# A change to a kernel

A Trainium2 kernel in Tile. Each change is traced through the code before it is run; then its result is given, and at the end why.

## The inputs

From the reference program:

~~~python
D_MODEL = 1024
BATCH = 1
SEQ = 2048
DEPTH = 1
CHUNK = 64
D_MIX = D_MODEL
D_A = D_MIX // 2
D_B = D_MIX - D_A
A_HEADS = 4
A_BLOCK = 128
A_HEAD_DIM = D_A // A_HEADS
B_HEADS = 4
B_DK = D_B // 2
B_DV = D_B
B_HEAD_K = B_DK // B_HEADS
B_HEAD_V = B_DV // B_HEADS
B_GATE_RANK = 16
B_GATE_TAU = 16.0
D_FF = 4 * D_MODEL
D_IN = 2 * D_A + 2 * B_DK + 2 * B_DV + B_GATE_RANK
EPS = 1e-6
kernel_name = "hybrid_gmlp_gla_sqrelu_sandwich"
_drawn_inputs = setup_inputs
def setup_inputs(seed: int = 0) -> dict:
    key = jax.random.key(seed)
    ks = jax.random.split(key, 20)
    n = jax.random.normal
    def gain(k, d):
        return 1.0 + 0.05 * n(k, (DEPTH, d), jnp.float32)
    return {
        "x": n(ks[0], (BATCH, SEQ, D_MODEL), jnp.float32),
        "pre_mix_g": gain(ks[1], D_MODEL),
        "w_in": n(ks[2], (DEPTH, D_MODEL, D_IN), jnp.float32) * D_MODEL ** -0.5,
        "gmlp_ln_g": gain(ks[3], D_A),
        "gmlp_ln_b": 0.02 * n(ks[4], (DEPTH, D_A), jnp.float32),
        "gmlp_ws": n(ks[5], (DEPTH, A_HEADS, A_BLOCK, A_BLOCK), jnp.float32) * A_BLOCK ** -0.5,
        "gmlp_bs": 1.0 + 0.1 * n(ks[6], (DEPTH, A_HEADS, A_BLOCK), jnp.float32),
        "gmlp_out_g": gain(ks[7], D_A),
        "gla_gate_w": n(ks[8], (DEPTH, B_GATE_RANK, B_DK), jnp.float32) * B_GATE_RANK ** -0.5,
        "gla_gate_b": 0.5 * n(ks[9], (DEPTH, B_DK), jnp.float32),
        "gla_out_g": gain(ks[10], B_DV),
        "w_out": n(ks[11], (DEPTH, D_MIX, D_MODEL), jnp.float32) * D_MIX ** -0.5,
        "post_mix_g": gain(ks[12], D_MODEL),
        "pre_ff_g": gain(ks[13], D_MODEL),
        "w_ff1": n(ks[14], (DEPTH, D_MODEL, D_FF), jnp.float32) * D_MODEL ** -0.5,
        "w_ff2": n(ks[15], (DEPTH, D_FF, D_MODEL), jnp.float32) * D_FF ** -0.5,
        "post_ff_g": gain(ks[16], D_MODEL),
    }
def setup_inputs(seed=0):
    import zlib
    import numpy as np
    out = dict(_drawn_inputs(seed))
    spreads = {}
    factors = {'gmlp_ln_g': 10.357,
     'gmlp_ln_b': 25.083,
     'gla_out_g': 2.869,
     'gmlp_bs': 3.854,
     'gmlp_out_g': 2.971}
    for name, (base, spread) in spreads.items():
        noise = np.random.default_rng([zlib.crc32(name.encode()), seed]).standard_normal(out[name].shape)
        drawn = base * np.exp(spread * noise) if base else spread * noise
        out[name] = __import__('jax').numpy.asarray(drawn.astype(out[name].dtype))
    for name, factor in factors.items():
        out[name] = (out[name] * factor).astype(out[name].dtype)
    return out
~~~

## The kernel

This version passes the check below.

~~~python
from contextlib import ExitStack
import numpy as np
import concourse.bass as bass
import concourse.tile as tile
from concourse import mybir
from concourse._compat import with_exitstack
F32 = mybir.dt.float32
F32R = mybir.dt.float32r
U32 = mybir.dt.uint32
AF = mybir.ActivationFunctionType
ALU = mybir.AluOpType
PSUM = bass.MemoryType.PSUM
DRAM = bass.MemoryType.DRAM
P = 128
D = 1024
S = 2048
KT = D // P
DFF = 4 * D
EPS = 1e-6
TB = 512
NB = S // TB
TPB = TB // P
NT = S // P
HALF = 1024
NH = S // HALF
TPH = HALF // P
FG = 4
NBIG = 40
NW = 6
NG = DFF // (P * FG)
GROUPS = {
    "vb": [(1536, 512)],
    "q": [(1024, 256), (2560, 16)],
    "k": [(1280, 256)],
    "g": [(2048, 512)],
    "v": [(512, 512)],
    "u": [(0, 512)],
}
def run_together(main, jobs, width=2, rate=1):
    active = []
    turn = 0
    for todo in main:
        for _ in range(rate if todo is None else todo):
            while len(active) < width and jobs:
                active.append(jobs.pop(0)())
            if not active:
                break
            turn %= len(active)
            if next(active[turn], "end") == "end":
                active.pop(turn)
            else:
                turn += 1
@with_exitstack
def trunk(
    ctx: ExitStack, tc, x, xt, pre_mix_g, w_in, ln_g, ln_b, wst, bst, out_g, gate_w, gate_b,
    w_out, post_mix_g, pre_ff_g, w1, w2, post_ff_g, tri, sel, mask, ident_in, out,
):
    nc = tc.nc
    v, a, pe, pool, dma = nc.vector, nc.scalar, nc.tensor, nc.gpsimd, nc.sync
    ctx.enter_context(tc.manual_schedule(engines={mybir.EngineType.PE}))
    cst = ctx.enter_context(tc.tile_pool(name="cst", bufs=1))
    big = ctx.enter_context(tc.tile_pool(name="big", bufs=NBIG))
    dram = ctx.enter_context(tc.tile_pool(name="dram", bufs=1, space=DRAM))
    ps = ctx.enter_context(tc.tile_pool(name="ps", bufs=4, space=PSUM))
    outp = ctx.enter_context(ExitStack())
    wp = outp.enter_context(tc.tile_pool(name="wp", bufs=1, reuse_waits="tile"))
    mixp = ctx.enter_context(ExitStack())
    mix = mixp.enter_context(tc.tile_pool(name="mix", bufs=1, side="right", reuse_waits="tile"))
    h_d = [dram.tile([P, D], F32, name=f"h_d{i}") for i in range(NT)]
    ht_d = [dram.tile([P, KT, TB], F32, name=f"ht_d{b}") for b in range(NB)]
    mhalf = cst.tile([P, 4], F32, name="mhalf")
    v.memset(mhalf, -0.5)
    gpre = cst.tile([P, KT], F32, name="gpre")
    dma.dma_start(gpre, pre_mix_g)
    ident = cst.tile([P, P], F32, name="ident")
    outg = cst.tile([P, KT], F32, name="outg")
    fgt = cst.tile([P, KT], F32, name="fgt")
    def slot(name, dt=F32):
        return big.tile([P, 512], dt, name=name, tag="big")
    def split_lo(out_lo, src, hi):
        v.tensor_tensor(out_lo, src, hi.bitcast(F32), ALU.subtract)
    def mm3(ps, ahi, alo, bhi, blo, start, stop):
        pe.matmul(ps, ahi, blo, start=start, stop=False)
        pe.matmul(ps, ahi, bhi, start=False, stop=False)
        pe.matmul(ps, alo, bhi, start=False, stop=stop)
    def bank(name, tag="mx"):
        return ps.tile([P, 512], F32, name=name, tag=tag)
    def rsqrt(small, ss, n, scale, name):
        r = small.tile([P, n], F32, name=f"rs_{name}", tag="rs", bufs=6)
        v.tensor_scalar(r, ss, scale, EPS, ALU.mult, ALU.add)
        pool.tensor_tensor(r, r, mhalf[:, :n], ALU.pow)
        return r
    lng = mix.tile([P, 512], F32, name="lng")
    lnb = mix.tile([P, 512], F32, name="lnb")
    gw = mix.tile([16, 256], F32, name="gw")
    gb = mix.tile([P, 256], F32, name="gb")
    wt = mix.tile([P, 512], F32, name="wt")
    bs = mix.tile([P, 4], F32, name="bs")
    msk = mix.tile([P, P], U32, name="msk")
    trif = mix.tile([P, 260], F32, name="trif")
    trir = mix.tile([P, 260], F32R, name="trir")
    stm = [mix.tile([P, 512], F32, name=f"stm{i}") for i in range(2)]
    qtm = [mix.tile([P, 512], F32, name=f"qtm{i}") for i in range(2)]
    pg = wp.tile([P, D], F32, name="pg")
    def consts():
        dma.dma_start(ident, ident_in)
        dma.dma_start(gw, gate_w)
        dma.dma_start(gb, gate_b.partition_broadcast(P))
        dma.dma_start(msk, mask)
        dma.dma_start(trif[:, 0:256], tri)
        dma.dma_start(trif[:, 256:258], sel)
        dma.dma_start(lng, ln_g.partition_broadcast(P))
        dma.dma_start(lnb, ln_b.partition_broadcast(P))
        dma.dma_start(wt, wst)
        dma.dma_start(bs, bst)
        dma.dma_start(outg, out_g)
        dma.dma_start(fgt, pre_ff_g)
        dma.dma_start(pg, post_mix_g.partition_broadcast(P))
        v.tensor_copy(trir[:, 0:258], trif[:, 0:258])
        v.memset(wt.rearrange("p (h i) -> p h i", h=4)[64:P, :, 0:64], 0.0)
        for s in stm + qtm:
            v.memset(s, 0.0)
    def stage(name):
        return wp.tile([P, 512], F32, name=name, tag="ws", bufs=4)
    def load_y(b, k):
        xs = stage(f"xt_{b}_{k}")
        dma.dma_start(xs, xt[k * P:(k + 1) * P, b * TB:(b + 1) * TB])
        hi, lo = slot(f"yh_{b}_{k}", F32R), slot(f"yl_{b}_{k}", F32R)
        a.activation(hi, xs, AF.Copy, scale=gpre[:, k:k + 1])
        v.scalar_tensor_tensor(lo, xs, gpre[:, k:k + 1], hi.bitcast(F32), ALU.mult, ALU.subtract)
        return hi, lo
    def load_w(name, src, cols, k, gain=None):
        st = stage(f"ws_{name}_{k}")
        at = 0
        for c0, c in cols:
            dma.dma_start(st[:, at:at + c], src[k * P:(k + 1) * P, c0:c0 + c])
            at += c
        hi = wp.tile([P, 512], F32R, name=f"wh_{name}_{k}", tag="wh", bufs=NW)
        lo = wp.tile([P, 512], F32R, name=f"wl_{name}_{k}", tag="wl", bufs=NW)
        hi, lo, st = hi[:, :at], lo[:, :at], st[:, :at]
        if gain is None:
            a.copy(hi, st)
            split_lo(lo, st, hi)
        else:
            a.activation(hi, st, AF.Copy, scale=gain)
            v.scalar_tensor_tensor(lo, st, gain, hi.bitcast(F32), ALU.mult, ALU.subtract)
        return hi, lo
    def product(name, ks, lhs, rhs, evac, todo=None):
        pss = None
        for k in ks:
            wh, wl = rhs(k)
            lh = [lhs(k, t) for t in range(TPB)]
            if pss is None:
                pss = [bank(f"pp_{name}_{t}", "mm") for t in range(TPB)]
            for t in range(TPB):
                mm3(pss[t][:, :wh.shape[-1]], *lh[t], wh, wl, k == ks[0], k == ks[-1])
            if k == ks[-1]:
                for t in range(TPB):
                    evac(t, pss[t][:, :wh.shape[-1]])
            yield todo
    def stats_x(b):
        ss = mix.tile([P, TPB], F32, name=f"ssx{b}", tag="ssx", bufs=2)
        for t in range(TPB):
            xr = wp.tile([P, D], F32, name=f"xr_{b}_{t}", tag="xr", bufs=2)
            i = b * TPB + t
            dma.dma_start(xr, x[i * P:(i + 1) * P, :])
            a.activation(xr, xr, AF.Square, accum_out=ss[:, t:t + 1])
        r = mix.tile([P, TPB], F32, name=f"rx{b}", tag="rx", bufs=2)
        v.tensor_scalar(r, ss, 1.0 / D, EPS, ALU.mult, ALU.add)
        pool.tensor_tensor(r, r, mhalf[:, :TPB], ALU.pow)
        return r
    z = {}
    ab = {}
    state = None
    def put(i, src, part):
        pt = bank(f"pt{i}_{part}")
        for k in range(4):
            pe.transpose(pt[:, k * P:(k + 1) * P], src[:, k * P:(k + 1) * P], ident)
        hi, lo = slot(f"abh{i}_{part}", F32R), slot(f"abl{i}_{part}", F32R)
        a.copy(hi, pt)
        split_lo(lo, pt, hi)
        ab[i, part] = (hi, lo)
    def gla(i):
        nonlocal state
        qlr, kk, vb, sg = z.pop(("q", i)), z.pop(("k", i)), z.pop(("vb", i)), z.pop(("g", i))
        p0 = bank(f"lt{i}")
        pe.transpose(p0[0:16, 0:P], qlr[:, 256:272], ident)
        lrt = mix.tile([16, P], F32, name=f"lrt{i}", tag="lrt", bufs=2)
        v.tensor_copy(lrt, p0[0:16, 0:P])
        yield
        p1 = bank(f"gt{i}")
        pe.matmul(p1[:, 0:256], lrt, gw, start=True, stop=True)
        xs = mix.tile([P, 256], F32, name=f"xs{i}", tag="xs", bufs=2)
        v.tensor_tensor(xs, p1[:, 0:256], gb, ALU.add)
        e = mix.tile([P, 256], F32, name=f"e{i}", tag="e", bufs=2)
        a.activation(e, xs, AF.Abs)
        a.activation(e, e, AF.Exp, scale=-1.0)
        a.activation(e, e, AF.Ln, bias=1.0)
        v.scalar_tensor_tensor(xs, xs, 0.0, e, ALU.min, ALU.subtract)
        lah = mix.tile([P, 256], F32R, name=f"lah{i}", tag="lah", bufs=2)
        lal = mix.tile([P, 256], F32R, name=f"lal{i}", tag="lal", bufs=2)
        v.tensor_copy(lah, xs)
        split_lo(lal, xs, lah)
        yield
        p2 = bank(f"cm{i}")
        for n, m in ((0, 0), (256, P)):
            pe.matmul(p2[:, n:n + 256], trir[:, m:m + P], lal, start=True, stop=False)
            pe.matmul(p2[:, n:n + 256], trir[:, m:m + P], lah, start=False, stop=True)
        p3 = bank(f"dc{i}")
        for hf in range(2):
            sl = slice(hf * P, (hf + 1) * P)
            pe.matmul(p3[:, 2 * hf:2 * hf + 2], lal[:, sl], trir[:, 256:258], start=True, stop=False)
            pe.matmul(p3[:, 2 * hf:2 * hf + 2], lah[:, sl], trir[:, 256:258], start=False, stop=True)
        e1 = mix.tile([P, 256], F32, name=f"e1_{i}", tag="e1", bufs=1)
        e2 = mix.tile([P, 256], F32, name=f"e2_{i}", tag="e2", bufs=1)
        e3 = mix.tile([P, 256], F32, name=f"e3_{i}", tag="e3", bufs=1)
        dec = mix.tile([P, 4], F32, name=f"dec{i}", tag="dec", bufs=3)
        a.activation(e1, p2[:, 0:256], AF.Exp)
        a.activation(e2, p2[:, 0:256], AF.Exp, scale=-1.0)
        a.activation(e3, p2[:, 256:512], AF.Exp)
        a.activation(dec, p3[:, 0:4], AF.Exp)
        qe = mix.tile([P, 256], F32, name=f"qe{i}", tag="qe", bufs=2)
        ke = mix.tile([P, 256], F32, name=f"ke{i}", tag="ke", bufs=2)
        kd = mix.tile([P, 256], F32, name=f"kd{i}", tag="kd", bufs=2)
        v.scalar_tensor_tensor(qe, qlr[:, 0:256], 0.125, e1, ALU.mult, ALU.mult)
        v.tensor_tensor(ke, kk, e2, ALU.mult)
        pool.tensor_tensor(kd, kk, e3, ALU.mult)
        yield
        p4 = bank(f"qk{i}")
        for n in range(2):
            pe.transpose(p4[:, n * P:(n + 1) * P], qe[:, n * P:(n + 1) * P], ident)
            pe.transpose(p4[:, 256 + n * P:256 + (n + 1) * P], ke[:, n * P:(n + 1) * P], ident)
        kt = mix.tile([P, 256], F32, name=f"kt{i}", tag="kt", bufs=2)
        a.copy(kt, p4[:, 256:512])
        qt = qtm[i % 2]
        qv = qt.rearrange("p (f h i) -> p f h i", f=2, h=2)
        pv = p4[:, 0:256].rearrange("p (f i) -> p f i", f=2)
        a.copy(qv[0:64, :, 0, :], pv[0:64])
        v.tensor_copy(qv[64:P, :, 1, :], pv[64:P])
        yield
        p5 = bank(f"sc{i}")
        for hf in range(2):
            sl = slice(hf * 256, (hf + 1) * 256)
            pe.matmul(p5[:, sl], kt[:, hf * P:(hf + 1) * P], qt[:, sl], start=True, stop=True)
        sm = stm[i % 2]
        v.copy_predicated(
            sm.rearrange("p (h i) -> p h i", h=4), msk.unsqueeze(1).broadcast_to([P, 4, P]),
            p5.rearrange("p (h i) -> p h i", h=4),
        )
        before = state
        if before is not None:
            sp = mix.tile([P, 256], F32, name=f"sp{i}", tag="sp", bufs=2)
            for hf in range(2):
                v.tensor_scalar(sp[:, hf * P:(hf + 1) * P], before[:, hf * P:(hf + 1) * P],
                                dec[:, 2 * hf:2 * hf + 1], None, ALU.mult)
        if i < NT - 1:
            p7 = bank(f"up{i}")
            for h in range(4):
                p0h, hf = (h % 2) * 64, h // 2
                pe.matmul(p7[p0h:p0h + 64, hf * P:(hf + 1) * P], kd[:, h * 64:(h + 1) * 64],
                          vb[:, h * P:(h + 1) * P], start=True, stop=True)
            state = mix.tile([P, 256], F32, name=f"st{i}", tag="st", bufs=2)
            for hf in range(2):
                sl = slice(hf * P, (hf + 1) * P)
                if before is None:
                    v.tensor_copy(state[:, sl], p7[:, sl])
                else:
                    v.scalar_tensor_tensor(state[:, sl], before[:, sl], dec[:, 2 * hf + 1:2 * hf + 2],
                                           p7[:, sl], ALU.mult, ALU.add)
        yield
        p6 = bank(f"o{i}")
        for h in range(4):
            hs, hf = slice(h * P, (h + 1) * P), h // 2
            pe.matmul(p6[:, hs], sm[:, hs], vb[:, hs], start=True, stop=before is None)
            if before is not None:
                pe.matmul(p6[:, hs], qt[:, hs], sp[:, hf * P:(hf + 1) * P], start=False, stop=True)
        ss = mix.tile([P, 4], F32, name=f"sso{i}", tag="sso", bufs=2)
        for h in range(4):
            a.activation(jk(i, h), p6[:, h * P:(h + 1) * P], AF.Square,
                         accum_out=ss[:, h:h + 1])
        r = rsqrt(mix, ss, 4, 1.0 / P, f"o{i}")
        for h in range(4):
            hs = slice(h * P, (h + 1) * P)
            v.scalar_tensor_tensor(sg[:, hs], p6[:, hs], r[:, h:h + 1], sg[:, hs], ALU.mult, ALU.mult)
        yield
        put(i, sg, 1)
    def jk(i, h):
        return mix.tile([P, P], F32, name=f"jo{i}_{h}", tag="jo", bufs=1)
    def gmlp(i):
        u, vv = z.pop(("u", i)), z.pop(("v", i))
        st = mix.tile([P, 6], F32, name=f"bn{i}", tag="bn", bufs=2)
        v.bn_stats(st, vv)
        mv = mix.tile([P, 2], F32, name=f"mv{i}", tag="mv", bufs=2)
        v.bn_aggr(mv, st)
        r = rsqrt(mix, mv[:, 1:2], 1, 1.0, f"v{i}")
        v.scalar_tensor_tensor(vv, vv, mv[:, 0:1], lng, ALU.subtract, ALU.mult)
        v.scalar_tensor_tensor(vv, vv, r, lnb, ALU.mult, ALU.add)
        yield
        p0 = bank(f"mixd{i}")
        for h in range(4):
            hs = slice(h * P, (h + 1) * P)
            pe.matmul(p0[:, hs], wt[:, hs], vv[:, hs], start=True, stop=True)
        for h in range(4):
            hs = slice(h * P, (h + 1) * P)
            v.scalar_tensor_tensor(u[:, hs], p0[:, hs], bs[:, h:h + 1], u[:, hs], ALU.add, ALU.mult)
        ss = mix.tile([P, 1], F32, name=f"ssa{i}", tag="ssa", bufs=2)
        a.activation(vv, u, AF.Square, accum_out=ss)
        r = rsqrt(mix, ss, 1, 1.0 / 512, f"a{i}")
        v.tensor_scalar(u, u, r, None, ALU.mult)
        yield
        put(i, u, 0)
    mm_out = {}
    def out_evac(b, hf):
        def go(t, pst):
            i = b * TPB + t
            if hf == 0:
                h = wp.tile([P, D], F32, name=f"h{i}", tag="h", bufs=4)
                ss = wp.tile([P, 2], F32, name=f"ssm{i}", tag="ssm", bufs=5)
                mm_out[i] = (h, ss)
            h, ss = mm_out[i]
            cs = slice(hf * 512, (hf + 1) * 512)
            a.activation(h[:, cs], pst, AF.Square, accum_out=ss[:, hf:hf + 1])
            v.tensor_tensor(h[:, cs], pst, pg[:, cs], ALU.mult)
        return go
    def hpost(i):
        b, t = i // TPB, i % TPB
        h, ss = mm_out.pop(i)
        xr = wp.tile([P, D], F32, name=f"xq{i}", tag="xr", bufs=2)
        dma.dma_start(xr, x[i * P:(i + 1) * P, :])
        v.tensor_tensor(ss[:, 0:1], ss[:, 0:1], ss[:, 1:2], ALU.add)
        r = rsqrt(wp, ss[:, 0:1], 1, 1.0 / D, f"m{i}")
        v.scalar_tensor_tensor(h, h, r, xr, ALU.mult, ALU.add)
        dma.dma_start(h_d[i], h)
        a.activation(xr, h, AF.Square, accum_out=ss[:, 1:2])
        r = rsqrt(wp, ss[:, 1:2], 1, 1.0 / D, f"h{i}")
        a.activation(xr, h, AF.Copy, scale=r)
        yield
        for hf in range(2):
            pt = bank(f"ht{i}_{hf}")
            for k in range(4):
                c = hf * 512 + k * P
                pe.transpose(pt[:, k * P:(k + 1) * P], xr[:, c:c + P], ident)
            hs = wp.tile([P, 512], F32, name=f"hts{i}_{hf}", tag="hts", bufs=2)
            v.tensor_tensor(
                hs.rearrange("p (k t) -> p k t", k=4), pt.rearrange("p (k t) -> p k t", k=4),
                fgt[:, hf * 4:hf * 4 + 4].unsqueeze(2).broadcast_to([P, 4, P]), ALU.mult,
            )
            dma.dma_start(ht_d[b][:, hf * 4:hf * 4 + 4, t * P:(t + 1) * P],
                          hs.rearrange("p (k t) -> p k t", k=4))
            if hf == 0:
                yield
    def row(t):
        return slice(t * P, (t + 1) * P)
    def out_proj(b, todo=None):
        for hf in range(2):
            yield from product(
                f"o{b}_{hf}", [4, 5, 6, 7, 0, 1, 2, 3],
                lambda k, t: tuple(z_[:, row(k % 4)] for z_ in ab[b * TPB + t, k // 4]),
                lambda k: load_w(f"o{b}_{hf}", w_out, [(hf * 512, 512)], k, outg[:, k:k + 1]),
                out_evac(b, hf), todo,
            )
    jobs = []
    def stream():
        for b in range(NB):
            ys = {}
            rx = None
            def y(k, t, b=b, ys=ys):
                if k not in ys:
                    ys[k] = load_y(b, k)
                return tuple(z_[:, row(t)] for z_ in ys[k])
            def keep(key, func):
                def go(t, pst):
                    i = b * TPB + t
                    if key in "qk":
                        zt = mix.tile([P, pst.shape[-1]], F32, name=f"z{key}_{i}", tag=f"z{key}", bufs=4)
                    else:
                        zt = slot(f"z{key}_{i}")
                    if func is None:
                        v.tensor_scalar(zt, pst, rx[:, t:t + 1], None, ALU.mult)
                    else:
                        a.activation(zt, pst, func, scale=rx[:, t:t + 1])
                    z[key, i] = zt
                return go
            def group(g, func):
                return product(f"{b}_{g}", range(KT), y,
                               lambda k: load_w(f"{b}_{g}", w_in, GROUPS[g], k), keep(g, func))
            def first():
                nonlocal rx
                if b > 0:
                    rx = stats_x(b)
                for k, todo in enumerate(group("g", AF.Silu)):
                    yield todo
                    if b == 0 and k == KT - 2:
                        rx = stats_x(b)
            yield from first()
            if b == 0:
                consts()
            yield from group("vb", AF.Copy)
            yield from group("q", None)
            yield from group("k", None)
            jobs.extend([lambda i=b * TPB + t: gla(i) for t in range(TPB)])
            if b > 0:
                yield from out_proj(b - 1)
                after = [lambda i=(b - 1) * TPB + t: hpost(i) for t in range(TPB)]
                if b < NB - 1:
                    jobs.extend(after)
            yield from group("v", AF.Gelu_apprx_tanh)
            yield from group("u", AF.Gelu_apprx_tanh)
            new = [lambda i=b * TPB + t: gmlp(i) for t in range(TPB)]
            jobs.extend(new)
            if b == NB - 1:
                jobs.extend(after)
        yield from out_proj(NB - 1, 4)
        yield 99
    run_together(stream(), jobs)
    mixp.close()
    outp_jobs = [lambda i=(NB - 1) * TPB + t: hpost(i) for t in range(TPB)]
    for j in outp_jobs:
        for _ in j():
            pass
    outp.close()
    f = ctx.enter_context(tc.tile_pool(name="f", bufs=1, side="right", reuse_waits="tile"))
    f2 = ctx.enter_context(tc.tile_pool(name="f2", bufs=1, reuse_waits="tile"))
    pfg = f2.tile([P, D], F32, name="pfg")
    dma.dma_start(pfg, post_ff_g.partition_broadcast(P))
    for half in range(NH):
        ht = {}
        def load_ht(j, k):
            st = slot(f"hs{half}_{j}_{k}")
            dma.dma_start(st, ht_d[half * 2 + j][:, k, :])
            hi, lo = slot(f"hth{half}_{j}_{k}", F32R), slot(f"htl{half}_{j}_{k}", F32R)
            a.copy(hi, st)
            split_lo(lo, st, hi)
            ht[j, k] = (hi, lo)
        acc = [None] * TPH
        for g in range(NG):
            fs, w2s = [], []
            for n in range(FG):
                c = g * FG + n
                st = f.tile([P, D], F32, name=f"w1s{half}_{c}", tag="stage", bufs=2)
                dma.dma_start(st, w1[c])
                w1h = f.tile([P, D], F32R, name=f"w1h{half}_{c}", tag="w1h", bufs=2)
                w1l = f.tile([P, D], F32R, name=f"w1l{half}_{c}", tag="w1l", bufs=2)
                a.copy(w1h, st)
                split_lo(w1l, st, w1h)
                fh = f.tile([P, HALF], F32R, name=f"fh{half}_{c}", tag="fh", bufs=FG)
                fl = f.tile([P, HALF], F32R, name=f"fl{half}_{c}", tag="fl", bufs=FG)
                for j in range(2):
                    pf = bank(f"pf{half}_{c}_{j}", "mm")
                    for k in range(KT):
                        if (j, k) not in ht:
                            load_ht(j, k)
                        sl = slice(k * P, (k + 1) * P)
                        mm3(pf, w1h[:, sl], w1l[:, sl], *ht[j, k], k == 0, k == KT - 1)
                    rl = slot(f"rl{half}_{c}_{j}")
                    js = slice(j * TB, (j + 1) * TB)
                    a.activation(rl, pf, AF.Relu)
                    a.activation(fh[:, js], rl, AF.Square)
                    v.scalar_tensor_tensor(rl, pf, 0.0, rl, ALU.max, ALU.mult)
                    split_lo(fl[:, js], rl, fh[:, js])
                fs.append((fh, fl))
            for n in range(FG):
                c = g * FG + n
                st = f.tile([P, D], F32, name=f"w2s{half}_{c}", tag="stage", bufs=2)
                dma.dma_start(st, w2[c * P:(c + 1) * P, :])
                w2h = f2.tile([P, D], F32R, name=f"w2h{half}_{c}", tag="w2h", bufs=FG)
                w2l = f2.tile([P, D], F32R, name=f"w2l{half}_{c}", tag="w2l", bufs=FG)
                a.copy(w2h, st)
                split_lo(w2l, st, w2h)
                w2s.append((w2h, w2l))
            for t in range(TPH):
                i = half * TPH + t
                last = g == NG - 1
                if g == 0:
                    acc[t] = f2.tile([P, D], F32, name=f"acc{half}_{t}", tag="acc", bufs=TPH)
                if last:
                    hr = [slot(f"hr{i}_{hf}") for hf in range(2)]
                    for hf in range(2):
                        dma.dma_start(hr[hf], h_d[i][:, hf * 512:(hf + 1) * 512])
                    ss = f2.tile([P, 2], F32, name=f"ssf{i}", tag="ssf", bufs=2)
                for hf in range(2):
                    cs = slice(hf * 512, (hf + 1) * 512)
                    po = bank(f"po{half}_{g}_{t}_{hf}")
                    for n in range(FG):
                        mm3(po, fs[n][0][:, row(t)], fs[n][1][:, row(t)], w2s[n][0][:, cs], w2s[n][1][:, cs],
                            n == 0, n == FG - 1)
                    if g == 0:
                        a.copy(acc[t][:, cs], po)
                    else:
                        v.tensor_tensor(acc[t][:, cs], acc[t][:, cs], po, ALU.add)
                    if last:
                        jf = slot(f"jf{i}_{hf}")
                        a.activation(jf, acc[t][:, cs], AF.Square, accum_out=ss[:, hf:hf + 1])
                        v.tensor_tensor(acc[t][:, cs], acc[t][:, cs], pfg[:, cs], ALU.mult)
                if last:
                    v.tensor_tensor(ss[:, 0:1], ss[:, 0:1], ss[:, 1:2], ALU.add)
                    r = rsqrt(f2, ss[:, 0:1], 1, 1.0 / D, f"f{i}")
                    for hf in range(2):
                        cs = slice(hf * 512, (hf + 1) * 512)
                        v.scalar_tensor_tensor(hr[hf], acc[t][:, cs], r, hr[hf], ALU.mult, ALU.add)
                        dma.dma_start(out[i * P:(i + 1) * P, cs], hr[hf])
def _constants():
    tau = 16.0
    j, i = np.arange(P)[:, None], np.arange(P)[None, :]
    mid = 64
    tri = np.zeros((P, 256), np.float32)
    tri[:, :P] = np.where((i >= mid) & (j >= mid) & (j <= i), 1 / tau, 0) - np.where(
        (i < mid) & (j > i) & (j < mid), 1 / tau, 0
    )
    tri[:, P:] = np.where(j > i, 1 / tau, 0)
    sel = np.zeros((P, 2), np.float32)
    sel[:mid, 0] = 1 / tau
    sel[:, 1] = 1 / tau
    mask = (j <= i).astype(np.uint32)
    return tri, sel, mask, np.eye(P, dtype=np.float32)
def kernel(x, pre_mix_g, w_in, gmlp_ln_g, gmlp_ln_b, gmlp_ws, gmlp_bs, gmlp_out_g, gla_gate_w, gla_gate_b,
           gla_out_g, w_out, post_mix_g, pre_ff_g, w_ff1, w_ff2, post_ff_g):
    import concourse.bacc as bacc
    from concourse.bass_utils import run_bass_kernel_spmd
    def c(z):
        return np.ascontiguousarray(z)
    x2 = c(np.asarray(x)[0])
    tri, sel, mask, ident = _constants()
    ins = {
        "x": x2,
        "xt": c(x2.T),
        "pre_mix_g": c(np.asarray(pre_mix_g)[0].reshape(KT, P).T),
        "w_in": c(np.asarray(w_in)[0]),
        "ln_g": c(np.asarray(gmlp_ln_g)[0]),
        "ln_b": c(np.asarray(gmlp_ln_b)[0]),
        "wst": c(np.asarray(gmlp_ws)[0].transpose(2, 0, 1).reshape(P, 512)),
        "bst": c(np.asarray(gmlp_bs)[0].T),
        "out_g": c(np.concatenate([np.asarray(gmlp_out_g)[0], np.asarray(gla_out_g)[0]]).reshape(KT, P).T),
        "gate_w": c(np.asarray(gla_gate_w)[0]),
        "gate_b": c(np.asarray(gla_gate_b)[0]),
        "w_out": c(np.asarray(w_out)[0]),
        "post_mix_g": c(np.asarray(post_mix_g)[0]),
        "pre_ff_g": c(np.asarray(pre_ff_g)[0].reshape(KT, P).T),
        "w1": c(np.asarray(w_ff1)[0].reshape(KT, P, DFF // P, P).transpose(2, 1, 0, 3).reshape(DFF // P, P, D)),
        "w2": c(np.asarray(w_ff2)[0]),
        "post_ff_g": c(np.asarray(post_ff_g)[0]),
        "tri": tri,
        "sel": sel,
        "mask": mask,
        "ident": ident,
    }
    nc = bacc.Bacc("TRN2", target_bir_lowering=False, num_devices=1)
    aps = [nc.dram_tensor(f"in_{n}", z.shape, mybir.dt.from_np(z.dtype), kind="ExternalInput").ap()
           for n, z in ins.items()]
    out = nc.dram_tensor("out_0", (S, D), F32, kind="ExternalOutput").ap()
    with tile.TileContext(nc) as tc:
        trunk(tc, *aps, out)
    r = run_bass_kernel_spmd(nc, [{f"in_{n}": z for n, z in ins.items()}], core_ids=[0])
    return r.results[0]["out_0"].reshape(1, S, D)
~~~

## The check

Each version is built for the chip and then run in the instruction-level simulator with its race detector on. The run must end, and the outputs must be finite and agree with the reference within bounds. A version can fail by a data race, a semaphore race, a deadlock, NaN or inf, wrong values, a read of memory that it has not written, or a refusal by the build. The simulator fills memory that was never written with NaN and refuses most reads of bytes that still belong to an earlier tile. Tile gives a tile its slot at its first write; tiles of one tag take their slots in the order in which the code first writes them, while other ready work may be reordered; a deadlock over slots is found when the kernel is built.

## Change 1, to the kernel above

~~~diff
--- before.py
+++ after.py
@@ -25,7 +25,7 @@
 NH = S // HALF
 TPH = HALF // P
 FG = 4
-NBIG = 40
+NBIG = 36
 NW = 6
 NG = DFF // (P * FG)
 GROUPS = {
@@ -36,20 +36,38 @@
     "v": [(512, 512)],
     "u": [(0, 512)],
 }
-def run_together(main, jobs, width=2, rate=1):
-    active = []
-    turn = 0
-    for todo in main:
-        for _ in range(rate if todo is None else todo):
-            while len(active) < width and jobs:
-                active.append(jobs.pop(0)())
-            if not active:
+class Jobs:
+    def __init__(self):
+        self.queue = []
+        self.active = []
+        self.now = 0
+    def add(self, *jobs):
+        self.queue.extend(jobs)
+    def step(self):
+        for j, (fn, most) in enumerate(self.queue):
+            if len(self.active) >= 4:
                 break
-            turn %= len(active)
-            if next(active[turn], "end") == "end":
-                active.pop(turn)
-            else:
-                turn += 1
+            if sum(x[0] == most for x in self.active) < most:
+                self.active.append([most, fn(), 0])
+                self.queue.pop(j)
+                break
+        for x in self.active:
+            if x[2] <= self.now:
+                wait = next(x[1], None)
+                if wait is None:
+                    self.active.remove(x)
+                else:
+                    x[2] = self.now + wait
+                return True
+        return False
+    def tick(self, steps=1):
+        self.now += 1
+        for _ in range(steps):
+            self.step()
+    def drain(self):
+        while self.queue or self.active:
+            if not self.step():
+                self.now += 1
 @with_exitstack
 def trunk(
     ctx: ExitStack, tc, x, xt, pre_mix_g, w_in, ln_g, ln_b, wst, bst, out_g, gate_w, gate_b,
@@ -59,7 +77,7 @@
     v, a, pe, pool, dma = nc.vector, nc.scalar, nc.tensor, nc.gpsimd, nc.sync
     ctx.enter_context(tc.manual_schedule(engines={mybir.EngineType.PE}))
     cst = ctx.enter_context(tc.tile_pool(name="cst", bufs=1))
-    big = ctx.enter_context(tc.tile_pool(name="big", bufs=NBIG))
+    big = ctx.enter_context(tc.tile_pool(name="big", bufs=1))
     dram = ctx.enter_context(tc.tile_pool(name="dram", bufs=1, space=DRAM))
     ps = ctx.enter_context(tc.tile_pool(name="ps", bufs=4, space=PSUM))
     outp = ctx.enter_context(ExitStack())
@@ -75,8 +93,8 @@
     ident = cst.tile([P, P], F32, name="ident")
     outg = cst.tile([P, KT], F32, name="outg")
     fgt = cst.tile([P, KT], F32, name="fgt")
-    def slot(name, dt=F32):
-        return big.tile([P, 512], dt, name=name, tag="big")
+    def slot(name, dt=F32, tag="big"):
+        return big.tile([P, 512], dt, name=name, tag=tag, bufs=4 if tag == "four" else NBIG)
     def split_lo(out_lo, src, hi):
         v.tensor_tensor(out_lo, src, hi.bitcast(F32), ALU.subtract)
     def mm3(ps, ahi, alo, bhi, blo, start, stop):
@@ -145,9 +163,11 @@
             a.activation(hi, st, AF.Copy, scale=gain)
             v.scalar_tensor_tensor(lo, st, gain, hi.bitcast(F32), ALU.mult, ALU.subtract)
         return hi, lo
-    def product(name, ks, lhs, rhs, evac, todo=None):
+    def product(name, ks, lhs, rhs, evac, steps=1, before_k=None):
         pss = None
         for k in ks:
+            if before_k and k in before_k:
+                before_k[k]()
             wh, wl = rhs(k)
             lh = [lhs(k, t) for t in range(TPB)]
             if pss is None:
@@ -157,18 +177,22 @@
             if k == ks[-1]:
                 for t in range(TPB):
                     evac(t, pss[t][:, :wh.shape[-1]])
-            yield todo
+            jobs.tick(steps)
     def stats_x(b):
-        ss = mix.tile([P, TPB], F32, name=f"ssx{b}", tag="ssx", bufs=2)
+        ss = mix.tile([P, 2, TPB], F32, name=f"ssx{b}", tag="ssx", bufs=2)
         for t in range(TPB):
-            xr = wp.tile([P, D], F32, name=f"xr_{b}_{t}", tag="xr", bufs=2)
-            i = b * TPB + t
-            dma.dma_start(xr, x[i * P:(i + 1) * P, :])
-            a.activation(xr, xr, AF.Square, accum_out=ss[:, t:t + 1])
+            for hf in range(2):
+                xr = stage(f"xr_{b}_{t}_{hf}")
+                i = b * TPB + t
+                dma.dma_start(xr, x[i * P:(i + 1) * P, hf * 512:(hf + 1) * 512])
+                a.activation(xr, xr, AF.Square, accum_out=ss[:, hf, t:t + 1])
+        ss, s2 = ss[:, 0, :], ss[:, 1, :]
+        v.tensor_tensor(ss, ss, s2, ALU.add)
         r = mix.tile([P, TPB], F32, name=f"rx{b}", tag="rx", bufs=2)
         v.tensor_scalar(r, ss, 1.0 / D, EPS, ALU.mult, ALU.add)
         pool.tensor_tensor(r, r, mhalf[:, :TPB], ALU.pow)
         return r
+    jobs = Jobs()
     z = {}
     ab = {}
     state = None
@@ -187,7 +211,7 @@
         pe.transpose(p0[0:16, 0:P], qlr[:, 256:272], ident)
         lrt = mix.tile([16, P], F32, name=f"lrt{i}", tag="lrt", bufs=2)
         v.tensor_copy(lrt, p0[0:16, 0:P])
-        yield
+        yield 1
         p1 = bank(f"gt{i}")
         pe.matmul(p1[:, 0:256], lrt, gw, start=True, stop=True)
         xs = mix.tile([P, 256], F32, name=f"xs{i}", tag="xs", bufs=2)
@@ -201,7 +225,7 @@
         lal = mix.tile([P, 256], F32R, name=f"lal{i}", tag="lal", bufs=2)
         v.tensor_copy(lah, xs)
         split_lo(lal, xs, lah)
-        yield
+        yield 3
         p2 = bank(f"cm{i}")
         for n, m in ((0, 0), (256, P)):
             pe.matmul(p2[:, n:n + 256], trir[:, m:m + P], lal, start=True, stop=False)
@@ -225,7 +249,7 @@
         v.scalar_tensor_tensor(qe, qlr[:, 0:256], 0.125, e1, ALU.mult, ALU.mult)
         v.tensor_tensor(ke, kk, e2, ALU.mult)
         pool.tensor_tensor(kd, kk, e3, ALU.mult)
-        yield
+        yield 2
         p4 = bank(f"qk{i}")
         for n in range(2):
             pe.transpose(p4[:, n * P:(n + 1) * P], qe[:, n * P:(n + 1) * P], ident)
@@ -237,7 +261,7 @@
         pv = p4[:, 0:256].rearrange("p (f i) -> p f i", f=2)
         a.copy(qv[0:64, :, 0, :], pv[0:64])
         v.tensor_copy(qv[64:P, :, 1, :], pv[64:P])
-        yield
+        yield 1
         p5 = bank(f"sc{i}")
         for hf in range(2):
             sl = slice(hf * 256, (hf + 1) * 256)
@@ -267,7 +291,7 @@
                 else:
                     v.scalar_tensor_tensor(state[:, sl], before[:, sl], dec[:, 2 * hf + 1:2 * hf + 2],
                                            p7[:, sl], ALU.mult, ALU.add)
-        yield
+        yield 2
         p6 = bank(f"o{i}")
         for h in range(4):
             hs, hf = slice(h * P, (h + 1) * P), h // 2
@@ -282,7 +306,7 @@
         for h in range(4):
             hs = slice(h * P, (h + 1) * P)
             v.scalar_tensor_tensor(sg[:, hs], p6[:, hs], r[:, h:h + 1], sg[:, hs], ALU.mult, ALU.mult)
-        yield
+        yield 2
         put(i, sg, 1)
     def jk(i, h):
         return mix.tile([P, P], F32, name=f"jo{i}_{h}", tag="jo", bufs=1)
@@ -295,7 +319,7 @@
         r = rsqrt(mix, mv[:, 1:2], 1, 1.0, f"v{i}")
         v.scalar_tensor_tensor(vv, vv, mv[:, 0:1], lng, ALU.subtract, ALU.mult)
         v.scalar_tensor_tensor(vv, vv, r, lnb, ALU.mult, ALU.add)
-        yield
+        yield 2
         p0 = bank(f"mixd{i}")
         for h in range(4):
             hs = slice(h * P, (h + 1) * P)
@@ -307,8 +331,12 @@
         a.activation(vv, u, AF.Square, accum_out=ss)
         r = rsqrt(mix, ss, 1, 1.0 / 512, f"a{i}")
         v.tensor_scalar(u, u, r, None, ALU.mult)
-        yield
+        yield 2
         put(i, u, 0)
+    def finish(b, part):
+        while any((i, part) not in ab for i in range(b * TPB, (b + 1) * TPB)):
+            if not jobs.step():
+                jobs.now += 1
     mm_out = {}
     def out_evac(b, hf):
         def go(t, pst):
@@ -325,7 +353,7 @@
     def hpost(i):
         b, t = i // TPB, i % TPB
         h, ss = mm_out.pop(i)
-        xr = wp.tile([P, D], F32, name=f"xq{i}", tag="xr", bufs=2)
+        xr = wp.tile([P, D], F32, name=f"xq{i}", tag="xr", bufs=3)
         dma.dma_start(xr, x[i * P:(i + 1) * P, :])
         v.tensor_tensor(ss[:, 0:1], ss[:, 0:1], ss[:, 1:2], ALU.add)
         r = rsqrt(wp, ss[:, 0:1], 1, 1.0 / D, f"m{i}")
@@ -334,7 +362,7 @@
         a.activation(xr, h, AF.Square, accum_out=ss[:, 1:2])
         r = rsqrt(wp, ss[:, 1:2], 1, 1.0 / D, f"h{i}")
         a.activation(xr, h, AF.Copy, scale=r)
-        yield
+        yield 3
         for hf in range(2):
             pt = bank(f"ht{i}_{hf}")
             for k in range(4):
@@ -348,81 +376,63 @@
             dma.dma_start(ht_d[b][:, hf * 4:hf * 4 + 4, t * P:(t + 1) * P],
                           hs.rearrange("p (k t) -> p k t", k=4))
             if hf == 0:
-                yield
+                yield 1
     def row(t):
         return slice(t * P, (t + 1) * P)
-    def out_proj(b, todo=None):
+    def out_proj(b, steps=2):
         for hf in range(2):
-            yield from product(
+            product(
                 f"o{b}_{hf}", [4, 5, 6, 7, 0, 1, 2, 3],
                 lambda k, t: tuple(z_[:, row(k % 4)] for z_ in ab[b * TPB + t, k // 4]),
                 lambda k: load_w(f"o{b}_{hf}", w_out, [(hf * 512, 512)], k, outg[:, k:k + 1]),
-                out_evac(b, hf), todo,
+                out_evac(b, hf), steps, {0: lambda: finish(b, 0)},
             )
-    jobs = []
-    def stream():
-        for b in range(NB):
-            ys = {}
-            rx = None
-            def y(k, t, b=b, ys=ys):
-                if k not in ys:
-                    ys[k] = load_y(b, k)
-                return tuple(z_[:, row(t)] for z_ in ys[k])
-            def keep(key, func):
-                def go(t, pst):
-                    i = b * TPB + t
-                    if key in "qk":
-                        zt = mix.tile([P, pst.shape[-1]], F32, name=f"z{key}_{i}", tag=f"z{key}", bufs=4)
-                    else:
-                        zt = slot(f"z{key}_{i}")
-                    if func is None:
-                        v.tensor_scalar(zt, pst, rx[:, t:t + 1], None, ALU.mult)
-                    else:
-                        a.activation(zt, pst, func, scale=rx[:, t:t + 1])
-                    z[key, i] = zt
-                return go
-            def group(g, func):
-                return product(f"{b}_{g}", range(KT), y,
-                               lambda k: load_w(f"{b}_{g}", w_in, GROUPS[g], k), keep(g, func))
-            def first():
-                nonlocal rx
-                if b > 0:
-                    rx = stats_x(b)
-                for k, todo in enumerate(group("g", AF.Silu)):
-                    yield todo
-                    if b == 0 and k == KT - 2:
-                        rx = stats_x(b)
-            yield from first()
-            if b == 0:
-                consts()
-            yield from group("vb", AF.Copy)
-            yield from group("q", None)
-            yield from group("k", None)
-            jobs.extend([lambda i=b * TPB + t: gla(i) for t in range(TPB)])
-            if b > 0:
-                yield from out_proj(b - 1)
-                after = [lambda i=(b - 1) * TPB + t: hpost(i) for t in range(TPB)]
-                if b < NB - 1:
-                    jobs.extend(after)
-            yield from group("v", AF.Gelu_apprx_tanh)
-            yield from group("u", AF.Gelu_apprx_tanh)
-            new = [lambda i=b * TPB + t: gmlp(i) for t in range(TPB)]
-            jobs.extend(new)
-            if b == NB - 1:
-                jobs.extend(after)
-        yield from out_proj(NB - 1, 4)
-        yield 99
-    run_together(stream(), jobs)
+    for b in range(NB):
+        ys = {}
+        def y(k, t):
+            if k not in ys:
+                ys[k] = load_y(b, k)
+            return tuple(z_[:, row(t)] for z_ in ys[k])
+        def keep(key, func):
+            def go(t, pst):
+                i = b * TPB + t
+                if key in "qk":
+                    zt = mix.tile([P, pst.shape[-1]], F32, name=f"z{key}_{i}", tag=f"z{key}", bufs=4)
+                else:
+                    zt = slot(f"z{key}_{i}", tag="four" if key == "g" else "big")
+                if func is None:
+                    v.tensor_scalar(zt, pst, rx[:, t:t + 1], None, ALU.mult)
+                else:
+                    a.activation(zt, pst, func, scale=rx[:, t:t + 1])
+                z[key, i] = zt
+            return go
+        def group(g, func):
+            product(f"{b}_{g}", range(KT), y, lambda k: load_w(f"{b}_{g}", w_in, GROUPS[g], k), keep(g, func), 2,
+                    {KT - 1: lambda: finish(b - 1, 1)} if g == "g" and b > 0 else None)
+        tiles = range(b * TPB, (b + 1) * TPB)
+        rx = stats_x(b)
+        if b == 0:
+            group("g", AF.Silu)
+            consts()
+        group("vb", AF.Copy)
+        group("q", None)
+        group("k", None)
+        if b > 0:
+            group("g", AF.Silu)
+        jobs.add(*((lambda i=i: gla(i), 2) for i in tiles))
+        if b > 0:
+            out_proj(b - 1)
+            post = [(lambda i=i - TPB: hpost(i), 3) for i in tiles]
+            if b < NB - 1:
+                jobs.add(*post)
+        group("v", AF.Gelu_apprx_tanh)
+        group("u", AF.Gelu_apprx_tanh)
+        jobs.add(*((lambda i=i: gmlp(i), 4) for i in tiles))
+    jobs.add(*post)
+    out_proj(NB - 1, 4)
     mixp.close()
-    outp_jobs = [lambda i=(NB - 1) * TPB + t: hpost(i) for t in range(TPB)]
-    for j in outp_jobs:
-        for _ in j():
-            pass
-    outp.close()
+    jobs.add(*((lambda i=i: hpost(i), 3) for i in tiles))
     f = ctx.enter_context(tc.tile_pool(name="f", bufs=1, side="right", reuse_waits="tile"))
-    f2 = ctx.enter_context(tc.tile_pool(name="f2", bufs=1, reuse_waits="tile"))
-    pfg = f2.tile([P, D], F32, name="pfg")
-    dma.dma_start(pfg, post_ff_g.partition_broadcast(P))
     for half in range(NH):
         ht = {}
         def load_ht(j, k):
@@ -458,7 +468,14 @@
                     a.activation(fh[:, js], rl, AF.Square)
                     v.scalar_tensor_tensor(rl, pf, 0.0, rl, ALU.max, ALU.mult)
                     split_lo(fl[:, js], rl, fh[:, js])
+                    jobs.tick(2)
                 fs.append((fh, fl))
+            if half == 0 and g == 0:
+                jobs.drain()
+                outp.close()
+                f2 = ctx.enter_context(tc.tile_pool(name="f2", bufs=1, reuse_waits="tile"))
+                pfg = f2.tile([P, D], F32, name="pfg")
+                dma.dma_start(pfg, post_ff_g.partition_broadcast(P))
             for n in range(FG):
                 c = g * FG + n
                 st = f.tile([P, D], F32, name=f"w2s{half}_{c}", tag="stage", bufs=2)
@@ -474,7 +491,7 @@
                 if g == 0:
                     acc[t] = f2.tile([P, D], F32, name=f"acc{half}_{t}", tag="acc", bufs=TPH)
                 if last:
-                    hr = [slot(f"hr{i}_{hf}") for hf in range(2)]
+                    hr = [slot(f"hr{i}_{hf}", tag="four") for hf in range(2)]
                     for hf in range(2):
                         dma.dma_start(hr[hf], h_d[i][:, hf * 512:(hf + 1) * 512])
                     ss = f2.tile([P, 2], F32, name=f"ssf{i}", tag="ssf", bufs=2)
~~~

### Trace

1. Hunks in order.
 - `NBIG` goes from 40 to 36. `slot` gains tag "four" with bufs 4, so the pool still holds 40 tiles.
 - `run_together` becomes class `Jobs`: at most 4 active, a per-kind limit `most`, waits counted in ticks.
 - `product` becomes a plain function with `before_k`, and calls `jobs.tick(steps)` after each k.
 - `stats_x` reads half rows through `stage` (tag "ws"); `ssx` grows to `[P, 2, TPB]`.
 - `gla`, `gmlp` and `hpost` yield wait counts. `finish` is new. Tag "xr" goes to 3 buffers.
 - The block loop is rewritten: group "g" runs last for b > 0, and the jobs are queued anew.
 - The last hposts, which come after `mixp.close()`, now run inside the first FF group. `outp.close()`, `f2` and `pfg` move behind `jobs.drain()`.
 - `hr` uses tag "four".

2. Space, since `f` now coexists with `wp`. In bytes per partition, `wp` is ws 8192, wh and wl 24576, xr 12288, h 16384, hts 4096, pg 4096, plus about 352 of small tiles: 69984. `f` is 8192 + 8192 + 8192 + 16384 + 16384 = 57344. `big` is 81920 and `cst` about 640. The sum is 209888, against 224 KiB less 16 KiB = 212992, which is the Trainium skill's SBUF accounting. The mixing phase has `mix` at about 53248 instead of `f`: 205792. Both fit. PSUM keeps two tags of 4 banks, 8 in all.

3. `stats_x`: each of the 8 columns of `ss` is written by an `accum_out` before `v.tensor_tensor(ss, ss, s2, ALU.add)`. Both inputs are SBUF and start at partition 0. The result is read in `keep` as `rx[:, t:t + 1]`. This closes.

4. Does a lookup in `ab` miss? For b > 0, `finish(b - 1, 1)` runs inside group "g" ahead of `out_proj(b - 1)`, and `finish(b, 0)` runs at k = 0. The last `out_proj(3, 4)` has no `finish` for part 1. The gla jobs of tiles 12 to 15 are added before `out_proj(2)`, which gives 16 ticks, and "v" and "u" give 16 more. With two at a time, gla(12) and gla(13) start at tick 1 and put at tick 12 (waits 1+3+2+1+2+2 = 11). gla(14) and gla(15) run from tick 13 to 24. That is below 32, so part 1 exists and no gla is left over.

5. "big" slots during `out_proj(b - 1)`: ys 16, vb 4, ab(b-1) 16, which is all 36. The first new puts come at tick 12, which is hf 1 with k = 7. By then p6 of those two tiles has been emitted, which frees two vb slots, and the hf 1 matmuls for k = 4..7, the last readers of the 8 old part-1 tiles, precede the puts on PE. The 4 tiles needed have room. This closes.

6. Tag "h" has bufs=4. `out_evac(b, 0)` first-writes four new `h` tiles, so every hpost of the previous block must release its `h`. For b = 1 and 2, the hposts of block b-1 are queued before "v" and "u" and run long before the next `out_proj`. For the last block, `post` (tiles 8..11) is queued behind the gmlps of 12..15 and only `out_proj(3, 4)` drives them. Are all four started before the evac of hf 0? Counting ticks from the entry:
 - k = 4, now 1: four gmlps start, each ready again at 3.
 - k = 5, now 2: nothing is ready.
 - k = 6, now 3: four second parts, ready at 5.
 - k = 7, now 4: nothing.
 - k = 0: `finish(3, 0)` finds nothing, sets now to 5, then four steps end the gmlps. Those steps also admit hpost 8, 9 and 10 as places open, but each step runs the gmlp at the front of the list.
 - tick of k = 0, now 6: hpost 8, 9 and 10 run their first parts, ready at 9. hpost 11 is refused by `sum(x[0] == most for x in self.active) < most`, since 3 < 3 is false.
 - k = 1 and k = 2, now 7 and 8: nothing.
 - k = 3: `evac` runs before `jobs.tick(steps)`, so hpost(11) has not been emitted.

7. The evac writes h12, h13, h14 and h15. h8, h9 and h10 can be released by the first parts already emitted. h15 needs the slot of h11, and h11 is still to be read by hpost(11). Code order alone does not settle this, because vector and scalar work may be reordered, so the dependences of hpost(11) decide.

8. The tick of k = 3, now 9, runs the second parts of hpost 8, 9 and 10: transposes of hf 0 only, then `yield 1`. Next, hf 1 takes four "mm" banks and emits the k = 4 matmuls. Only after them, at now 10, come the last transposes of hpost 8 and then 9 and 10, with hpost(11)'s first part in the fourth step.

9. hpost(11) updates `h` with `v.scalar_tensor_tensor(h, h, r, xr, ALU.mult, ALU.add)`, so it needs an "xr" tile. The three buffers are held by xq8, xq9 and xq10 until `pe.transpose(pt[:, k * P:(k + 1) * P], xr[:, c:c + P], ident)` for hf 1. Those transposes stand behind hf 1's first matmuls on PE, which `tc.manual_schedule(engines={mybir.EngineType.PE})` keeps in the written order.

10. The cycle: the hf 1 matmul for t = 3 needs the bank of hf 0, t = 3. That bank is read by the evac into h15. h15 waits for h11, h11 waits for hpost(11), which waits for an xr buffer. That buffer waits for a PE transpose standing behind the blocked matmul. Could a spare slot break it? "h" has exactly 4 slots, "mm" exactly 4 banks, "xr" exactly 3 buffers, and `stats_x` no longer uses xr. None is spare.

11. Did the earlier code avoid this? It spent `todo` 4 on each of 7 k steps, 28 job steps, with no waits: 12 for the gmlps and 12 for the hposts. All hposts were emitted before that evac. The added waits and the limit of 3 are what delay hpost(11).

12. Remaining places: `mixp.close()` follows `finish(3, 0)` and all glas, so no remaining job writes `mix`. The last hposts use `wp`, which stays open until `jobs.drain()`. `pfg` and `acc` are first used after `f2` opens. `hr` in "four" needs 2 slots per tile out of 4. No further fault appears.

13. The finding of steps 6 to 10 follows from the emission order and fixed slot counts, on every schedule that keeps PE in code order. The forecast is a deadlock over the slots of "h", "xr" and "mm" in the last `out_proj`, found while the kernel is built, before any value is computed.

Verdict before the run: it deadlocks (chance of passing: 5 in 100).

### Result

The version deadlocked.

~~~text
DeadlockException: Deadlock detected!
Tile xq11_7780 (needed by I-7781, InstDMACopy from kernel.py::357) is waiting for a slot of tag 'xr' of pool 'wp' (bufs=3); all of that tag's slots are held by xq10_7627, xq8_7601, xq9_7614.
Tile hr2_0_12203 (needed by I-12205, InstDMACopy from kernel.py::496) is waiting for a slot of tag 'four' of pool 'big' (bufs=4); all of that tag's slots are held by hr0_0_12109, hr0_1_12110, hr1_0_12156, hr1_1_12157.
Tile h15_7706 (needed by I-7708, InstActivation from kernel.py::350) is waiting for a slot of tag 'h' of pool 'wp' (bufs=4); all of that tag's slots are held by h11_6615, h12_7694, h13_7698, h14_7702.
Tile w2s0_0_8437 (needed by I-8438, InstDMACopy from kernel.py::482) is waiting for a slot of tag 'stage' of pool 'f' (bufs=2); all of that tag's slots are held by w1s0_2_8234, w1s0_3_8339.
Tile wh_o3_1_2_7901 (needed by I-7903, InstActivation from kernel.py::163) is waiting for a slot of tag 'wh' of pool 'wp' (bufs=6); all of that tag's slots are held by wh_o3_1_0_7857, wh_o3_1_1_7883, wh_o3_1_4_7736, wh_o3_1_5_7795, wh_o3_1_6_7813, wh_o3_1_7_7831.
Tile w1h0_2_8236 (needed by I-8238, InstTensorCopy from kernel.py::454) is waiting for a slot of tag 'w1h' of pool 'f' (bufs=2); all of that tag's slots are held by w1h0_0_7949, w1h0_1_8152.
Tile pp_o3_1_3_7743 (needed by I-7753, InstMatmult from kernel.py::101) is waiting for a slot of tag 'mm' of pool 'ps' (bufs=4); all of that tag's slots are held by pp_o3_0_3_7384, pp_o3_1_0_7740, pp_o3_1_1_7741, pp_o3_1_2_7742.
If the tiles on a line above must be live at the same time, raise bufs= for their tag or give some of them another tag.
  line 568, in kernel: with tile.TileContext(nc) as tc:
~~~

## Trying a fix

Steps 6 to 10 found this cycle. The message matches: `h15` waits while `h11` holds its slot; `xq11` waits on xq8, xq9 and xq10; `pp_o3_1_3` waits on `pp_o3_0_3`. A repair must emit hpost(11)'s first part before that evac; a fourth `xr` would need 213984 of about 212,800 bytes.

~~~diff
--- before.py
+++ after.py
@@ -339,4 +339,8 @@
                 jobs.now += 1
     mm_out = {}
+    def finish_h(b):
+        while any(i in mm_out for i in range((b - 1) * TPB, b * TPB)):
+            if not jobs.step():
+                jobs.now += 1
     def out_evac(b, hf):
         def go(t, pst):
@@ -386,5 +390,5 @@
                 lambda k, t: tuple(z_[:, row(k % 4)] for z_ in ab[b * TPB + t, k // 4]),
                 lambda k: load_w(f"o{b}_{hf}", w_out, [(hf * 512, 512)], k, outg[:, k:k + 1]),
-                out_evac(b, hf), steps, {0: lambda: finish(b, 0)},
+                out_evac(b, hf), steps, {0: lambda: finish(b, 0), 3: lambda: finish_h(b)},
             )
     for b in range(NB):
~~~

Before hf 0's k = 3 matmuls, the loop completes hpost 8, 9 and 10 and emits hpost(11)'s first part. Their transposes now precede the blocking matmul on PE, so xr and then h11 come free. Earlier blocks have already popped their tiles, so the loop does nothing there. Space is unchanged. The remaining risk is a hidden fault where the last hposts overlap the first FF group; at most three are active there, matching three xr buffers. Chance of passing: 84 in 100.

The patched version passed the check.

The run confirms that the added steps break the cycle and that the space fits; the patched version was not run on a chip. The patch cures the fault and keeps the waits and limits. It gives up the hposts' spacing before hf 0's k = 3. "A repair must emit hpost(11)'s first part before that evac" is too strong: hpost 8's last transposes before the blocked hf 1 matmul would open the cycle.

## Why change 1 failed

The rule that decides: a wait for a pool slot cannot end if all of that tag's slots are held and the release of each needs an instruction placed behind the waiting one on an engine kept in code order. It comes from the fixed `bufs` counts and `manual_schedule` on PE. Before the change, job steps without tick waits put the releasing hposts ahead of the evac.

On a chip. The build stops while the instructions are being ordered, so no program exists and nothing reaches a chip.

The trace in hindsight. Steps 6 to 10 decided it, and their tick counts recount correctly.

Step 1 is false in "group "g" runs last for b > 0": it is the fourth of six groups, before "v" and "u". Nothing later rests on it.

Step 11 recounts correctly, and so do the space sums in step 2. The closings of steps 3 to 5 are not contradicted by the patched version, which keeps those lines.

To carry over. When jobs that release pool slots get delays or a concurrency limit, count by hand which of them are emitted before the next first write of that tag, and check whether what they still need stands behind the blocked instruction on an engine kept in code order.
